# A change to a kernel

A Trainium2 kernel in raw Bass. Each change is traced through the code before it is run; then its result is given, and at the end why.

## The inputs

From the reference program:

~~~python
D_MODEL = 1024
BATCH = 1
SEQ = 512
DEPTH = 2
CHUNK = 64
N_A_LAYERS = DEPTH // 2
N_B_LAYERS = DEPTH - N_A_LAYERS
A_HEADS = 8
A_KEY_DIM = 128
A_VAL_DIM = D_MODEL // A_HEADS
A_FORGET_DIM = A_HEADS * A_KEY_DIM
A_IN_DIM = 2 * A_FORGET_DIM + 2 * D_MODEL
B_HEADS = 16
B_HEAD_DIM = D_MODEL // B_HEADS
B_DIM = B_HEADS * B_HEAD_DIM
B_PAST_CHUNKS = 8
B_BAND = (B_PAST_CHUNKS + 1) * CHUNK
REL_CLIP = 256
N_REL = REL_CLIP + CHUNK
FFN_DIM = -(-8 * D_MODEL // (3 * 256)) * 256
NORM_EPS = 1e-6
N_MOD = 6
MASK_VALUE = -1e30
MIN_FORGET = 1e-30
DEPTH_2 = 1
D_INNER = D_MODEL
M_WIDTH = D_INNER // 2
M_HEADS = 4
M_HEAD_DIM = M_WIDTH // M_HEADS
H_WIDTH = D_INNER - M_WIDTH
H_GROUPS = 8
HYENA_ORDER = 2
N_DIR = 2
CHUNK_2 = 128
FILTER_EMB = 33
FILTER_HIDDEN = 64
N_SIN = 3
DECAY_TARGET = 1e-2
FAST_DECAY_PCT = 0.3
SLOW_DECAY_PCT = 1.5
D_FF = 4 * D_MODEL
N_GATE = 2 * N_DIR * M_HEADS
EPS = 1e-6
OFF_MQ = 0
OFF_MK = OFF_MQ + M_WIDTH
OFF_HV = OFF_MK + M_WIDTH
def setup_inputs(seed=0):
    out = dict(first_inputs(seed))
    for name, value in second_inputs(seed + 1).items():
        if name != "x":
            out[name + "_2"] = value
    return out
def setup_inputs(seed=0):
    import zlib
    import numpy as np
    out = dict(_drawn_inputs(seed))
    spreads = {}
    factors = {'norm_mix': 6.774,
     'norm_ffn': 4.657,
     'a_out_norm': 7.838,
     'kv_norm': 8.0,
     'b_rel_bias': 2.927}
    for name, (base, spread) in spreads.items():
        noise = np.random.default_rng([zlib.crc32(name.encode()), seed]).standard_normal(out[name].shape)
        drawn = base * np.exp(spread * noise) if base else spread * noise
        out[name] = __import__('jax').numpy.asarray(drawn.astype(out[name].dtype))
    for name, factor in factors.items():
        out[name] = (out[name] * factor).astype(out[name].dtype)
    return out
~~~

## The kernel

This version passes the check below. Parts that the changes do not touch are left out, as marked.

~~~python
# ... lines 1 to 3 stand in the diff
from concourse import mybir
F32 = mybir.dt.float32
F32R = mybir.dt.float32r
I8 = mybir.dt.int8
ALU = mybir.AluOpType
ACT = mybir.ActivationFunctionType
AX = mybir.AxisListType
P = 128
SEQ = 512
D = 1024
KC = D // P
TB = SEQ // P
SLOT = 2048
A_HEADS = 8
B_HEADS = 16
HD = D // B_HEADS
REL_CLIP = 256
CHUNK = 64
FFN = 2816
M_HEADS = 4
# ... lines 24 to 30 left out
MASK_VALUE = -1e30
# ... lines 32 to 45 left out
MLP_CH = D_FF // P
FFN_G = FFN_CH // 2
MLP_G = MLP_CH // 2
# ... lines 49 to 54 stand in the diff
        for i in range(n):
            s.append(("W", label, i))
            s.extend([("M",)] * mods)
# ... lines 58 to 60 left out
    s.extend([("M",)] * M_DIRECT)
# ... lines 62 to 99 left out
PAIR_STEPS = 10
HEAD_START = [16, 35, 46, 58, 70, 90, 101, 114, 125]
def plan_heads():
    at = {}
# ... lines 104 to 137 left out
    places, before, last = [], [], {}
# ... lines 139 to 211 left out
PAIRS = B_HEADS // 2
NORM = {"mix0": 0, "ffn0": 9, "kv": 10, "ffn1": 11, "final": 12, "pre2": 13, "post2": 14, "mlp_pre2": 15, "mlp_post2": 16}
MAIN = {"mix0": 0, "ffn0": 1, "kv": 2, "ffn1": 3, "final": 4, "pre2": 5, "post2": 6, "mlp_pre2": 7, "mlp_post2": 8}
U_SPEC, U_MIX0, U_YA, U_FFN0, U_KV, U_MIX1, U_O, U_FFN1, U_PRE2 = 0, 8, 16, 24, 32, 40, 48, 52, 60
# ... lines 216 to 221 left out
MRING = 6
FROM_NORM = {"mix0": 0, "ffn0": 8, "kv": 16, "mix1": 24, "ffn1": 32, "pre2": 40, "mlp_pre2": 48}
def build(nc, A, stop=None):
    hi_ring, raw_ring = 2, 3
    ctx = ExitStack()
    with ctx:
        def sb(name, shape, dt=F32):
            return ctx.enter_context(nc.sbuf_tensor(name, shape, dt))
        def sem(name):
            return ctx.enter_context(nc.semaphore(name))
        bank = [ctx.enter_context(nc.psum_tensor(f"bank{i}", [P, SEQ], F32)) for i in range(8)]
# ... lines 233 to 242 left out
        macc = sb("macc", [P, MRING, 256])
# ... lines 244 to 246 left out
        onec = sb("onec", [P, 1])
        ident = sb("ident", [P, P])
# ... lines 249 to 252 left out
        scr = sb("scr", [P, 8, SEQ])
# ... lines 254 to 268 left out
        def view(ap, *dims):
            letters = "abcd"[:len(dims)]
            return ap.rearrange(f"p ({' '.join(letters)}) -> p {' '.join(letters)}", **dict(zip(letters, dims)))
        ar = Arena()
# ... lines 273 to 285 left out
        ar = Arena()
# ... lines 287 to 295 left out
        zf = scr[:, 2, :]
        ar = Arena()
        ff_s = view(ar(2 * SEQ), 2, SEQ)
        ff_h = view(ar(2 * SEQ), 2, SEQ)
        Facc = view(ar(KC * SEQ), KC, SEQ)
        ar = Arena()
# ... lines 302 to 312 stand in the diff
        ar = Arena()
        m_qk = view(ar(8 * SEQ), 8, SEQ)
        m_h = m_qk[:, 0:M_HEADS, :]
        m_v = view(ar(TB * HW), TB, HW)
        m_og = view(ar(M_HEADS * SEQ), M_HEADS, SEQ)
        m_w = view(ar(4 * 1280), 4, 1280)
        m_tri = view(ar(2 * P), 2, P)
        m_sel = view(ar(M_HEADS * P), M_HEADS, P)
# ... lines 321 to 333 left out
        ar = Arena(M_HEADS * SEQ)
# ... lines 335 to 343 left out
        raw_in = [sem(f"raw_in{i}") for i in range(raw_ring)]
        hi_done, lo_done = sem("hi_done"), sem("lo_done")
        m_hooked, m_pooled, m_step = sem("m_hooked"), sem("m_pooled"), sem("m_step")
        mod_sum, mod_col, acol_done = sem("mod_sum"), sem("mod_col"), sem("acol_done")
        product = sem("product")
        free = {"act": sem("out_free_act"), "dve": sem("out_free_dve")}
        gfree = {"act": sem("gram_free_act"), "dve": sem("gram_free_dve")}
        gram_ready = sem("gram_ready")
        vec_in, filt_in, x_in, mask_in, rel_in0, rel_in1, m_in = (
            sem(x) for x in ("vec_in", "filt_in", "x_in", "mask_in", "rel_in0", "rel_in1", "m_in"))
        rel_in = [rel_in0, rel_in1]
        rel_ready, mask_ready, taps_in = sem("rel_ready"), sem("mask_ready"), sem("taps_in")
        const_ready = sem("const_ready")
        cact_ready, lb_d, lb_e, lb_ready = sem("cact_ready"), sem("lb_d"), sem("lb_e"), sem("lb_ready")
        h_upd, sq_done, sq_add = sem("h_upd"), sem("sq_done"), sem("sq_add")
        n_col, n_root, n_diag, n_bc = (sem(x) for x in ("n_col", "n_root", "n_diag", "n_bc"))
        u_t, u_h, u_l = sem("u_t"), sem("u_h"), sem("u_l")
        g_h, g_l = sem("g_h"), sem("g_l")
        vlink, plink = sem("vlink"), sem("plink")
        f_red, f_sin, tap_done = sem("f_red"), sem("f_sin"), sem("tap_done")
        spec_ev = sem("spec_ev")
# ... lines 365 to 372 stand in the diff
            sem(x) for x in ("mg_q", "mg_e", "mg_l", "mg_rows", "mg_tr", "mg_cc", "mg_em"))
        ml_mb, ml_a, ml_w, ml_m, ml_s, ml_p, ml_num, ml_nev, ml_den, ml_rd, ml_bc, ml_h, ml_sq, ml_bf = (
            sem(x) for x in ("ml_mb", "ml_a", "ml_w", "ml_m", "ml_s", "ml_p", "ml_num", "ml_nev", "ml_den", "ml_rd",
                             "ml_bc", "ml_h", "ml_sq", "ml_bf"))
        ml_col, ml_root, ml_diag, ml_nbc, ml_y = (sem(x) for x in ("ml_col", "ml_root", "ml_diag", "ml_nbc", "ml_y"))
        sp_in = [sem("sp_in0"), sem("sp_in1")]
        hy_y, hy_sq, hy_rs, hy_rt, hy_n, hy_tr, hy_yf = (
            sem(x) for x in ("hy_y", "hy_sq", "hy_rs", "hy_rt", "hy_n", "hy_tr", "hy_yf"))
        out_done = sem("out_done")
        block = ctx.enter_context(nc.Block())
        def vcol(name, i=0):
            return vec[:, VEC[name][0] + i:VEC[name][0] + i + 1]
        def vcols(name):
            return vec[:, VEC[name][0]:VEC[name][1]]
# ... lines 387 to 393 stand in the diff
        def used(label, i):
            return USED[W_AT[(label, i)]]
        def released(n):
            names = {v: k for k, v in NORM.items()}
            if n not in names:
                return a_yd, n
            name = names[n]
            if name in ("final", "post2"):
                return h_upd, 8 if name == "final" else 16
            return u_t, FROM_NORM["mix1" if name == "kv" else name] + 8
        def finished(name, c):
            first = {"ffn0": "wo0", "kv": f"fo0_{FFN_G - 1}", "ffn1": "wo1", "final": f"fo1_{FFN_G - 1}", "post2": "wo2",
                     "mlp_post2": f"mout{MLP_G - 1}"}
            if name == "mix0":
                return x_in, 16
            if name in ("pre2", "mlp_pre2"):
                return h_upd, (0 if name == "pre2" else 8) + c + 1
# ... lines 411 to 416 stand in the diff
            return ap.rearrange("p (n two m) -> p n two m", two=2, m=m)[:, :, 0, :]
        def right_half(ap, m):
            return ap.rearrange("p (n two m) -> p n two m", two=2, m=m)[:, :, 1, :]
        @block.sync
        def _(sp):
            sp.dma_start(vec[:, :], A["vec"]).then_inc(vec_in, 16)
            sp.dma_start(f_w1[0:FE, :], A["filt_w1"]).then_inc(filt_in, 16)
            sp.dma_start(f_z[0:FE, :], A["filt_z"]).then_inc(filt_in, 16)
            sp.dma_start(f_w2[0:FH, :, :], A["filt_w23"]).then_inc(filt_in, 16)
            where = []
            w = m = 0
            for s, item in enumerate(STREAM):
                if s >= raw_ring:
# ... lines 430 to 436 stand in the diff
                if item[0] == "W":
                    src = A["wts"][W_SOURCE[w]]
                    where.append(("W", w))
                    w += 1
                else:
                    src = A["wts"][M_SOURCE + m]
                    where.append(("M", m))
                    m += 1
                sp.dma_start(raw[s % raw_ring][:, :], src).then_inc(raw_in[s % raw_ring], 16)
            sp.wait_ge(h_upd, 24)
            sp.dma_start(A["out"].rearrange("(c p) t -> p c t", p=P), H[:, :, :]).then_inc(out_done, 16)
            sp.wait_ge(out_done, 16)
        @block.gpsimd
        def _(pl):
            links = [0]
            def link(ins):
                ins.then_inc(plink, 1)
                links[0] += 1
                pl.wait_ge(plink, links[0])
            def sum_mods():
                pl.wait_ge(u_l, U_FFN0 + KC)
                for m in range(M_POOLED, NM):
                    s = M_STREAM[m]
                    src = raw[s % raw_ring]
# ... lines 461 to 465 left out
                    if m >= MRING:
                        pl.wait_ge(mod_sum, m - MRING + 1)
                    pl.tensor_tensor(macc[:, m % MRING, :], src[:, 0:256], src[:, 256:512], ALU.add).then_inc(m_pooled, 1)
            pl.memset(zcol[:, 0:1], 0.0).then_inc(const_ready, 1)
            pl.memset(zcol[:, 1:2], EPS).then_inc(const_ready, 1)
            pl.memset(onec[:, :], 1.0).then_inc(const_ready, 1)
            pl.memset(ones[:, :], 1.0).then_inc(const_ready, 1)
            pl.dma_start(f_w4[0:FH, :], A["filt_w4"]).then_inc(taps_in, 16)
            pl.dma_start(win, A["window"]).then_inc(taps_in, 16)
            pl.dma_start(f_bias[0:1, :], A["filt_bias"]).then_inc(taps_in, 16)
            pl.dma_start(ident[:, :], A["ident"]).then_inc(taps_in, 16)
            pl.dma_start(masks, A["masks"]).then_inc(mask_in, 16)
# ... lines 478 to 492 stand in the diff
            pl.wait_ge(m_in, 32)
            def mask_of(h):
# ... lines 495 to 502 left out
            for h in range(M_HEADS):
# ... lines 504 to 506 left out
                for d in range(2):
                    blocks = [m_w[:, 2 * (h % 2) + d, m_off[d][i]:] for i in range(TB)]
                    total = m_sum[:, d, :]
                    if d == 0:
# ... lines 511 to 513 left out
                        ins = pl.tensor_tensor(total[:, 3 * P:SEQ], total[:, 3 * P:SEQ], blocks[3][:, 0:P], ALU.add)
                    else:
# ... lines 516 to 518 left out
                        ins = pl.tensor_tensor(total[:, 0:P], total[:, 0:P], blocks[0][:, 0:P], ALU.add)
# ... lines 520 to 530 left out
        def _(pe):
# ... lines 532 to 541 left out
            def claim(n):
                if BEFORE[n] is not None:
# ... lines 544 to 547 left out
                pe.wait_ge(lo_done, w + 1)
                return w, w_hi[w % hi_ring], w_lo[w % hi_ring]
# ... lines 550 to 563 stand in the diff
                pe.wait_ge(cact_ready, 1)
                pe.wait_ge(raw_in[s % raw_ring], 16 * (s // raw_ring + 1))
                for j in range(2):
                    for k in range(KC):
                        c = k * 256 + j * P
                        mm = pe.matmul(bank[7][:, 2 * m + j:2 * m + j + 1], src[:, c:c + P], cact[:, k:k + 1],
                                       start=(k == 0), stop=(k == KC - 1))
                mm.then_inc(mod_sum, 1)
            def wait_u(count):
                pe.wait_ge(u_l, count)
# ... lines 574 to 638 left out
            def norm(name):
                n = NORM[name]
                pe.wait_ge(sq_add, 8 * (MAIN[name] + 1))
                if n:
                    pe.wait_ge(*released(n - 1))
# ... lines 644 to 647 left out
            for i in range(3):
                b = claim(i)
                if i == 0:
                    mm = pe.matmul(b[0:FH, :], f_w1[0:FE, :], f_z[0:FE, :], start=True, stop=True)
                else:
# ... lines 653 to 659 stand in the diff
                for t in range(TB):
                    for d in (0, 1):
                        n = FIRST[f"taps{o}"] + 2 * t + d
# ... lines 663 to 672 stand in the diff
                slot_four("spec", 2 * o, first, *sums,
                          (lambda k: (g_l, k + 1)) if o == 0 else (lambda k: (u_l, 4 + k + 1)))
# ... lines 675 to 678 left out
                for j in range(5):
                    b = claim(first + 4 + j)
                    sh, sl = difs if j else sums
                    for k in range(4):
                        pe.wait_ge(*((u_l, k + 1) if o == 0 else (g_l, 4 + k + 1)))
# ... lines 684 to 694 left out
            def pairs(h, step):
# ... lines 696 to 702 left out
                else:
                    pe.wait_ge(a_lvl, 8 * h + step - 1)
# ... lines 705 to 718 left out
            def head_out(h):
# ... lines 720 to 727 left out
                for t in range(TB):
                    pe.matmul(b[:, t * P:(t + 1) * P], v[:, t, :], a_p[:, h % 2, t, :], start=(t == 0), stop=False,
                              skip_group_check=True)
# ... lines 731 to 733 left out
                for t in (0, 1):
                    mm = pe.matmul(b[:, 256:512], v[:, t, :], a_off[:, 256 + t * 256:512 + t * 256], start=False, stop=(t == 1),
                                   skip_group_check=True)
# ... lines 737 to 777 left out
            def query_steps(i):
                w, hi, lo = weights("qq", i)
                banks = [claim(FIRST["qq"] + 2 * i + j) for j in range(2)]
                for k in range(KC):
                    wait_u(U_MIX1 + k + 1)
                    for j in range(2):
                        c = k * 256 + j * P
                        mm = three(banks[j][:, :], hi[:, c:c + P], lo[:, c:c + P], u_hi[:, k, :], u_lo[:, k, :],
                                   k == 0, k == KC - 1)
                        if k == KC - 1:
                            complete(mm, FIRST["qq"] + 2 * i + j, w if j else None)
                    yield
            def out_steps(i):
                w, hi, lo = weights("wo1", i)
                banks = [claim(FIRST["wo1"] + 2 * i + j) for j in range(2)]
                for k in range(KC):
                    pe.wait_ge(*o_ready(k))
                    oh, ol = (x[:, (G_O + k) % NG, :] for x in (g_hi, g_lo)) if k < 4 else (x[:, k, :] for x in (u_hi, u_lo))
                    for j in range(2):
                        c = k * 256 + j * P
                        mm = three(banks[j][:, :], hi[:, c:c + P], lo[:, c:c + P], oh, ol, k == 0, k == KC - 1)
                        if k == KC - 1:
                            complete(mm, FIRST["wo1"] + 2 * i + j, w if j else None)
                    yield
            def scores(g, j):
                if j == 0:
                    pe.wait_ge(*free_of(FIRST["qq"] + g))
                n = (j + 1) * P
                for h in (2 * g, 2 * g + 1):
                    e = pair_event(h, j)
                    if e >= 2:
                        pe.wait_ge(at_sc, e - 1)
                    r = (h % 2) * HD
# ... lines 811 to 868 stand in the diff
            norm("pre2")
            slot_std("mgate", 0, FIRST["mgate"], U_PRE2, nout=1)
            for i in range(4):
                slot_std("mqk", i, FIRST["mqk"] + 2 * i, U_PRE2)
                if i == 1:
                    pe.wait_ge(mg_rows, 1)
                    for what in range(2):
                        for d in range(2):
                            for j in range(TB):
                                c = (what * 8 + d * TB + j) * M_HEADS
                                rows = (gs if what == 0 else gt)[0:M_HEADS, d, j * P:(j + 1) * P]
# ... lines 880 to 990 left out
        def _(act):
# ... lines 992 to 1001 left out
            def ahead(label, i):
                feed(W_AT[(label, i)] + hi_ring - 1)
# ... lines 1004 to 1041 left out
            for o in (0, 1):
                for t in range(TB):
                    for x in (0, 1):
                        act.wait_ge(tap_done, 8 * o + 2 * t + x + 1)
                        src = tap[:, 2 * x + t % 2, :]
# ... lines 1047 to 1058 left out
                def spectrum(f):
# ... lines 1060 to 1068 left out
                    else:
# ... lines 1070 to 1072 left out
                        src, scale = (b[0:1, :], 1.0 / (2 * SEQ)) if f == 0 else (spec_ny[0:1, :], 1.0)
# ... lines 1074 to 1092 left out
            def do(events):
                for kind, h, step in events:
                    if kind == "columns":
                        root(1 + h)
                    if kind == "out":
                        step = PAIR_STEPS
# ... lines 1099 to 1139 left out
            def split_y(heads):
                for h in heads:
                    act.wait_ge(a_gated, h + 1)
                    act.wait_ge(product, used("g0", 3))
                    act.activation(u_hi[:, h, :], a_y[:, h, :], ACT.Copy).then_inc(u_h, 1)
# ... lines 1145 to 1148 left out
            def ffn(layer, ucount, gcount, sg):
                ahead_done = 0
                for g in range(FFN_G + 1):
                    if g < FFN_G:
                        for i in (2 * g, 2 * g + 1):
                            n = FIRST[f"fi{layer}_{i}"]
                            ahead(f"fi{layer}", i)
                            if i >= 2:
                                act.wait_ge(*free_of(FIRST[f"fi{layer}_{i - 2}"] + 1))
# ... lines 1158 to 1161 left out
                            act.activation(g_hi[:, (gcount + i) % NG, :], ff_h[:, i % 2, :], ACT.Copy).then_inc(g_h, 1)
# ... lines 1163 to 1174 left out
            for i in range(4):
                ahead("vv", i)
                if i % 2:
                    for j in range(TB):
                        evacuate(FIRST[f"vv{i // 2}"] + j, b_v[:, j, (i // 2) * 512:(i // 2 + 1) * 512])
            modulated("mix1", U_MIX1, SC1_1, SH1_1, lambda c: used("vv", 3))
            def queries(i):
                for c in (2 * i, 2 * i + 1):
# ... lines 1183 to 1224 stand in the diff
            root(NORM["ffn1"])
            modulated("ffn1", U_FFN1, SC2_1, SH2_1, lambda c: used("wo1", 3))
            ffn("1", U_FFN1, G_FFN1, FFN_CH)
            squares("final", H)
            root(NORM["final"])
            squares("pre2", H)
            root(NORM["pre2"])
# ... lines 1232 to 1241 left out
            act.activation(gt[0:M_HEADS], gt[0:M_HEADS], ACT.Exp, scale=-1.0).then_inc(mg_e, 1)
            act.wait_ge(mg_e, 1)
            act.activation(gt[0:M_HEADS], gt[0:M_HEADS], ACT.Ln, bias=onec[0:M_HEADS, 0:1]).then_inc(mg_l, 1)
            for i in range(4):
# ... lines 1246 to 1252 left out
                if i == 2:
                    act.wait_ge(mg_tr, 1)
                    act.wait_ge(mg_cc, 1)
                    act.activation(m_em, bank[7][:, 32:64], ACT.Exp, scale=-1.0).then_inc(mg_cc, 1)
# ... lines 1257 to 1264 left out
            def weights_of(h):
                for d in range(2):
                    act.wait_ge(ml_a, 2 * h + d + 1)
                    w = m_w[:, 2 * (h % 2) + d, :]
                    act.activation(w, w, ACT.Exp, scale=-1.0).then_inc(ml_w, 1)
# ... lines 1270 to 1370 left out
        def _(dve):
            links = [0]
            def link(ins):
                ins.then_inc(vlink, 1)
                links[0] += 1
                dve.wait_ge(vlink, links[0])
# ... lines 1377 to 1397 left out
            def ahead(label, i):
                feed(W_AT[(label, i)] + hi_ring - 1)
# ... lines 1400 to 1408 left out
            def add_square(name, c):
# ... lines 1410 to 1415 left out
                else:
                    dve.wait_ge(sq_add, 8 * k + c)
                    dve.tensor_tensor(ssum, ssum, sq[c % 2], ALU.add).then_inc(sq_add, 1)
# ... lines 1419 to 1430 left out
            def normalised(name, n, count, gain, shift=None):
# ... lines 1432 to 1434 left out
                def lower(c):
                    dve.wait_ge(u_h, count + c + 1)
                    hi = u_hi[:, c, :].bitcast(F32)
                    if shift is None:
                        ins = dve.tensor_tensor(u_lo[:, c, :], tn[c % 4], hi, ALU.subtract)
                    else:
                        ins = dve.scalar_tensor_tensor(u_lo[:, c, :], tn[c % 4], mcol(shift, c), hi, ALU.add, ALU.subtract)
                    ins.then_inc(u_l, 1)
                for c in range(KC):
                    if c >= 4:
                        dve.wait_ge(u_l, count + c - 3)
# ... lines 1446 to 1454 left out
            def residual(first, c, gate, before):
# ... lines 1456 to 1458 left out
                dve.scalar_tensor_tensor(H[:, c, :], b[:, :], mcol(gate, c), H[:, c, :], ALU.mult, ALU.add).then_inc(free["dve"], 1)
            def sum_mod(m, k):
                s = M_STREAM[m]
                src, acc = raw[s % raw_ring], macc[:, m % MRING, :]
                if k == 0:
                    dve.wait_ge(cact_ready, 1)
                    dve.wait_ge(raw_in[s % raw_ring], 16 * (s // raw_ring + 1))
                    if m >= MRING:
# ... lines 1467 to 1473 stand in the diff
            dve.wait_ge(const_ready, 4)
            dve.tensor_tensor(lbt[:, 0, :], vcols("a_lb"), vcols("a_lb"), ALU.subtract).then_inc(lb_d, 1)
            dve.wait_ge(lb_e, 1)
            link(dve.reciprocal(lbt[:, 2, :], lbt[:, 1, :]))
            link(dve.tensor_tensor(lbt[:, 3, :], lbt[:, 1, :], lbt[:, 2, :], ALU.mult))
            link(dve.tensor_tensor(lbt[:, 4, :], lbt[:, 3, :], lbt[:, 3, :], ALU.subtract))
            link(dve.tensor_scalar(lbt[:, 5, :], lbt[:, 4, :], -1.0, 1.0, ALU.mult, ALU.add))
            link(dve.tensor_scalar(lbt[:, 6, :], lbt[:, 5, :], -1.0, None, ALU.mult))
            for i in range(3):
                a, k, r, s = (f_a[0:FH, x, :] for x in (1, 2, 0, 3))
                dve.tensor_scalar(a, read(i)[0:FH, :], vcol("filt_b", i)[0:FH], vcol("filt_fr", i)[0:FH],
                                  ALU.add, ALU.mult).then_inc(free["dve"], 1)
                dve.wait_ge(*free_of(i))
                link(dve.tensor_scalar(k, a, 1.0 / TWO_PI, ROUND, ALU.mult, ALU.add))
                link(dve.tensor_scalar(k, k, -ROUND, None, ALU.add))
# ... lines 1489 to 1494 stand in the diff
                    src = tap[:, 2 * x + t % 2, :]
                    if o == x:
                        lower_g(4 * o + t, src)
                    else:
                        lower_u(4 * o + t, 4 * o + t, src)
            for o in (0, 1):
                for t in range(TB):
# ... lines 1502 to 1508 left out
                    dve.tensor_tensor(tap[:, t % 2, :], f_tf, f_tb, ALU.add).then_inc(tap_done, 1)
# ... lines 1510 to 1634 left out
            add_square("kv", KC - 1)
            factors(NORM["kv"])
            take_mods(MODS_KV)
            modulated("kv", NORM["kv"], U_KV, KSC, KSH)
            for label in ("kk", "vv"):
                for i in range(4):
                    ahead(label, i)
# ... lines 1642 to 1693 stand in the diff
                for c in (2 * i, 2 * i + 1):
                    residual("wo1", c, G1_1, free_of(FIRST[f"fo0_{FFN_G - 1}"] + c))
# ... lines 1696 to 1698 left out
            factors(NORM["ffn1"])
            modulated("ffn1", NORM["ffn1"], U_FFN1, SC2_1, SH2_1)
# ... lines 1701 to 1703 left out
            dve.wait_ge(n_bc, NORM["final"] + 1)
# ... lines 1705 to 1712 left out
            def outer_taps(n, c, count):
# ... lines 1714 to 1717 left out
                dve.scalar_tensor_tensor(y[:, 0:SEQ - 1], b[:, 1:SEQ], vec[:, w + 40 + c:w + 40 + c + 1], y[:, 0:SEQ - 1],
                                         ALU.mult, ALU.add).then_inc(free["dve"], 1)
# ... lines 1720 to 1724 left out
            rows = [x[0:M_HEADS] for x in (gi, gf, gt, gs)]
# ... lines 1726 to 1802 left out
            for o in (0, 1):
# ... lines 1804 to 1809 left out
                for f in range(4):
# ... lines 1811 to 1827 left out
                    ins = dve.tensor_tensor(ys, ab, ba, ALU.add)
# ... lines 1829 to 1913 left out
W_SOURCE, PACKED = [], []
# ... lines 1915 to 1919 left out
M_SOURCE = len(PACKED)
def pack(inputs):
# ... lines 1922 to 1962 left out
    kv = f["kv_w"]
# ... lines 1964 to 1970 left out
    def rows(w, g):
        return by_rows(w[256 * g:256 * (g + 1)], 2)
    def slot(label, i):
# ... lines 1974 to 1992 left out
        src = {"wo0": f["a_w_out"][0], "kk": kv[:, :D], "qq": f["b_w_q"][0], "wo1": f["b_w_o"][0], "mqk": w2, "mo": w2[:, 3072:],
# ... lines 1994 to 2030 left out
def kernel(**inputs):
# ... lines 2032 to 2035 left out
    arrays, A = {}, {}
    for name, a in pack(inputs).items():
        a = np.ascontiguousarray(a)
        arrays[f"in_{name}"] = a
        A[name] = nc.dram_tensor(f"in_{name}", a.shape, mybir.dt.from_np(a.dtype), kind="ExternalInput").ap()
    A["out"] = nc.dram_tensor("out", (D, SEQ), F32, kind="ExternalOutput").ap()
# ... lines 2042 to 2044 left out
~~~

## The check

Each version is built for the chip and then run in the instruction-level simulator with its race detector on. The run must end, and the outputs must be finite and agree with the reference within bounds. A version can fail by a data race, a semaphore race, a deadlock, NaN or inf, wrong values, a read of memory that it has not written, or a refusal by the build. The simulator fills memory that was never written with NaN and refuses most reads of bytes that still belong to an earlier tile.

## Change 1, to the kernel above

~~~diff
--- before.py
+++ after.py
@@ -1,3 +1,4 @@
+import itertools
 import math
 from contextlib import ExitStack
 import concourse.bass as bass
@@ -49,6 +50,7 @@
 M_DIRECT = 8
 M_HOOKED = 12
 M_POOLED = M_DIRECT + M_HOOKED
+M_STEPPED = [1, 3, 5, 7, *range(M_DIRECT, M_POOLED)]
 def plan_stream():
     s = []
     def w(label, n, mods=0):
@@ -302,11 +304,11 @@
         b_k = view(ar(KC * SEQ), KC, SEQ)
         b_q = view(ar(KC * SEQ), KC, SEQ)
         b_v = view(ar(TB * D), TB, D)
-        b_T = view(ar(2 * SEQ), 2, SEQ)
-        b_off = [0, 128, 384, 768]
-        b_s = [ar(1280), ar(1280), macc[:, :, :].rearrange("p a b -> p (a b)")[:, 0:1280]]
-        pt_row, pt_words = 384, 3 * 384 + SEQ
-        b_pt = [scr[:, :, :].rearrange("p a b -> p (a b)")[:, x * pt_words:(x + 1) * pt_words] for x in (0, 1)]
+        b_short = [view(ar(768), 768) for _ in range(4)]
+        b_long = [macc[:, :, :].rearrange("p a b -> p (a b)")[:, x * SEQ:(x + 1) * SEQ] for x in range(3)] + [ar(SEQ)]
+        b_off = [0, 128, 384]
+        b_pt = view(scr[:, 0:4, :].rearrange("p a b -> p (a b)"), 2, 2, SEQ)
+        b_T = scr[:, 4:8, :]
         b_mx = ar(16)
         b_sm = ar(16)
         b_rc = ar(16)
@@ -365,8 +367,8 @@
         spec_out = [sem("spec_out0"), sem("spec_out1")]
         a_keys, a_qf, a_lvl, a_os, a_yd, a_gated = (sem(x) for x in ("a_keys", "a_qf", "a_lvl", "a_os", "a_yd", "a_gated"))
         sg_done = sem("sg_done")
-        at_s, at_sc, at_mx, at_e, at_p, at_tr, at_pt, at_o = (
-            sem(x) for x in ("at_s", "at_sc", "at_mx", "at_e", "at_p", "at_tr", "at_pt", "at_o"))
+        at_s, at_sc, at_mx, at_e, at_p, at_tr, at_pt, at_v = (
+            sem(x) for x in ("at_s", "at_sc", "at_mx", "at_e", "at_p", "at_tr", "at_pt", "at_v"))
         cv_y, cv_q, tr_done, tr_ev = (sem(x) for x in ("cv_y", "cv_q", "tr_done", "tr_ev"))
         ml_sum = sem("ml_sum")
         mg_q, mg_e, mg_l, mg_rows, mg_tr, mg_cc, mg_em = (
@@ -387,7 +389,7 @@
         def mcol(v, c):
             return modc[:, v * KC + c:v * KC + c + 1]
         def summed(m):
-            return (m_hooked, m - M_DIRECT + 1) if m < M_POOLED else (m_pooled, m - M_POOLED + 1)
+            return (m_hooked, M_STEPPED.index(m) + 1) if m < M_POOLED else (m_pooled, m - M_POOLED + 1)
         def free_of(n):
             who, value = FREES[n]
             return free[who], value
@@ -411,6 +413,10 @@
             return free_of(FIRST[first[name]] + c)
         def pair_event(h, j):
             return 8 * (h // 2) + 2 * j + h % 2
+        def score_tile(h, j):
+            return b_long[h % 4] if j == TB - 1 else b_short[h % 4][:, b_off[j]:b_off[j] + (j + 1) * P]
+        def score_col(h, j):
+            return pair_event(h, j) % 16
         def o_ready(pc):
             return (g_l, G_O + pc + 1) if pc < 4 else (u_l, U_O + pc - 3)
         def left_half(ap, m):
@@ -430,7 +436,7 @@
                     kind, n = where[s - raw_ring]
                     if kind == "W":
                         sp.wait_ge(lo_done, n + 1)
-                    elif n < M_DIRECT:
+                    elif n < M_DIRECT and n not in M_STEPPED:
                         sp.wait_ge(mod_sum, n + 1)
                     else:
                         sp.wait_ge(*summed(n))
@@ -478,15 +484,15 @@
             pl.wait_ge(mask_in, 16)
             pl.tensor_copy(a_mask, masks.rearrange("p (l t) -> p l t", l=NLEV)).then_inc(mask_ready, 1)
             sum_mods()
-            pl.wait_ge(*finished("kv", KC - 1))
+            pl.wait_ge(u_l, U_MIX1 + KC)
             for h in range(B_HEADS):
-                if h >= 2:
-                    pl.wait_ge(at_sc, pair_event(h - 2, TB - 1) + 1)
-                pl.dma_start(b_T[:, h % 2, :], A["rel"][h]).then_inc(rel_in[h % 2], 16)
+                if h >= 4:
+                    pl.wait_ge(at_sc, pair_event(h - 4, TB - 1) + 1)
+                pl.dma_start(b_T[:, h % 4, :], A["rel"][h]).then_inc(rel_in[h % 2], 16)
                 if h % 2:
                     for g in (h - 1, h):
                         pl.wait_ge(rel_in[g % 2], 16 * (g // 2 + 1))
-                        pl.memset(b_T[0:CHUNK, g % 2, SEQ - CHUNK:SEQ], MASK_VALUE).then_inc(rel_ready, 1)
+                        pl.memset(b_T[0:CHUNK, g % 4, SEQ - CHUNK:SEQ], MASK_VALUE).then_inc(rel_ready, 1)
             pl.wait_ge(*finished("final", KC - 1))
             pl.dma_start(m_tri, A["tri"]).then_inc(m_in, 16)
             pl.dma_start(m_sel[0:M_HEADS, :, :], A["sel"]).then_inc(m_in, 16)
@@ -550,14 +556,16 @@
             def mods(w):
                 for m in range(M_DIRECT, NM):
                     if M_BEFORE[m] == w:
-                        pe.wait_ge(*summed(m))
                         for sums, vectors in MOD_POINTS:
                             if sums == m:
                                 pe.wait_ge(mod_col, vectors)
-                        for j in range(2):
-                            mm = pe.matmul(bank[7][:, 2 * m + j:2 * m + j + 1],
-                                           macc[:, m % MRING, j * P:(j + 1) * P], onec[:, :], start=True, stop=True)
-                        mm.then_inc(mod_sum, 1)
+                        mod_columns(m)
+            def mod_columns(m):
+                pe.wait_ge(*summed(m))
+                for j in range(2):
+                    mm = pe.matmul(bank[7][:, 2 * m + j:2 * m + j + 1],
+                                   macc[:, m % MRING, j * P:(j + 1) * P], onec[:, :], start=True, stop=True)
+                mm.then_inc(mod_sum, 1)
             def direct_mod(m):
                 s = M_STREAM[m]
                 src = raw[s % raw_ring]
@@ -653,7 +661,9 @@
                     pe.wait_ge(f_sin, i)
                     mm = pe.matmul(b[0:FH, :], f_w2[0:FH, i - 1, :], f_h[0:FH, i - 1, :], start=True, stop=True)
                 complete(mm, i)
-                direct_mod(i)
+                if i:
+                    mod_columns(2 * i - 1)
+                direct_mod(2 * i)
             pe.wait_ge(f_sin, 3)
             pe.wait_ge(taps_in, 16 * 4)
             for o in (0, 1):
@@ -663,10 +673,12 @@
                         b = claim(n)
                         c = (2 * d + o) * HW
                         complete(pe.matmul(b[:, :], f_h[0:FH, 2, t * P:(t + 1) * P], f_w4[0:FH, c:c + HW], start=True, stop=True), n)
-                    if o == 0:
-                        direct_mod(3 + t)
-                if o == 0:
-                    direct_mod(7)
+                    if o == 0 and t == 0:
+                        mod_columns(5)
+                    if o == 0 and t == 1:
+                        direct_mod(6)
+                    if o == 0 and t == 2:
+                        mod_columns(7)
                 first = FIRST[f"spec{o}"]
                 sums = (g_hi, g_lo) if o == 0 else (u_hi[:, 4:8, :], u_lo[:, 4:8, :])
                 difs = (u_hi[:, 0:4, :], u_lo[:, 0:4, :]) if o == 0 else (g_hi, g_lo)
@@ -811,58 +823,57 @@
                     pe.matmul(bank[2 + h % 2][:, 0:n], b_q[r:r + HD, g, j * P:n], b_k[r:r + HD, g, 0:n],
                               start=True, stop=True).then_inc(at_s, 1)
             def turn(h, j):
-                n = 4 * h + j
-                pe.wait_ge(at_p, n + 1)
-                if n >= 2:
-                    pe.wait_ge(at_pt, n - 1)
+                e = pair_event(h, j)
+                pe.wait_ge(at_p, e + 1)
+                if e >= 2:
+                    pe.wait_ge(at_pt, e - 1)
                 for i in range(j + 1):
-                    c = b_off[j] + i * P
-                    mm = pe.transpose(bank[4 + j % 2][:, i * P:(i + 1) * P], b_s[h % 3][:, c:c + P], ident[:, :])
+                    mm = pe.transpose(bank[4 + h % 2][:, i * P:(i + 1) * P], score_tile(h, j)[:, i * P:(i + 1) * P], ident[:, :])
                 mm.then_inc(at_tr, 1)
-            def weighted(g):
-                pe.wait_ge(at_pt, 8 * (g + 1))
-                if g >= 2:
+            def weighted(g, j):
+                pe.wait_ge(at_pt, pair_event(2 * g + 1, j) + 1)
+                if j == 0 and g >= 2:
                     pe.wait_ge(*o_ready(g - 2))
-                for i in range(TB):
+                for i in range(j + 1):
                     for x in (0, 1):
                         h = 2 * g + x
-                        c = i * pt_row + i * P
-                        mm = pe.matmul(bank[6 + g % 2][x * HD:(x + 1) * HD, i * P:SEQ], b_v[:, i, h * HD:(h + 1) * HD],
-                                       b_pt[x][:, c:c + SEQ - i * P], start=(i == 0), stop=(i == 3), skip_group_check=True)
-                mm.then_inc(at_o, 1)
+                        mm = pe.matmul(bank[6 + g % 2][x * HD:(x + 1) * HD, j * P:(j + 1) * P], b_v[:, i, h * HD:(h + 1) * HD],
+                                       b_pt[:, x, j % 2, i * P:(i + 1) * P], start=(i == 0), stop=(i == j))
+                mm.then_inc(at_v, 1)
             for step in query_steps(0):
                 pass
             pe.wait_ge(mod_col, NVMOD)
             pe.wait_ge(*released(NORM["kv"]))
             pe.wait_ge(*free_of(FIRST["vv1"] + 3))
-            steps = query_steps(1)
+            queries = [query_steps(i) for i in range(1, 4)]
+            outs = [out_steps(i) for i in range(4)]
+            fill = {}
+            for n in range(24):
+                fill[(n // TB - 2, n % TB)] = queries[n // KC]
             for j in range(TB):
-                scores(0, j)
-                next(steps)
-            for g in range(PAIRS):
-                if g in (1, 3):
-                    steps = query_steps(2 + g // 2)
-                if g == 6:
-                    steps = out_steps(0)
+                fill[(4, j)] = outs[0]
+            for g in (5, 6, 7):
+                fill[(g, 2)] = outs[0]
+            for at in ((6, 0), (6, 1), (6, 3), (7, 0), (7, 1), (7, 3)):
+                fill[at] = outs[1]
+            for g in range(-2, PAIRS):
                 for j in range(TB):
-                    turn(2 * g, j)
-                    if g + 1 < PAIRS:
-                        scores(g + 1, j)
-                    if g < 5 or g == 6:
-                        next(steps)
-                if g in (0, 2, 4):
-                    assert next(steps, None) is None
-                for j in range(TB):
-                    turn(2 * g + 1, j)
-                    if g == 7 and j < 2:
-                        next(steps)
-                weighted(g)
-            for step in steps:
+                    if g >= 0:
+                        turn(2 * g, j)
+                        turn(2 * g + 1, j)
+                    if g + 2 < PAIRS:
+                        scores(g + 2, j)
+                    if (g, j) == (6, 0):
+                        pe.wait_ge(at_sc, 4 * B_HEADS)
+                    if (g, j) in fill:
+                        next(fill[(g, j)])
+                    if (g, j) in ((-1, 3), (1, 3), (3, 3)):
+                        assert next(fill[(g, j)], None) is None
+                    if TB * g + j >= 1:
+                        weighted((TB * g + j - 1) // TB, (j - 1) % TB)
+            weighted(PAIRS - 1, TB - 1)
+            for step in itertools.chain(*outs):
                 pass
-            pe.wait_ge(at_sc, 4 * B_HEADS)
-            for i in range(1, 4):
-                for step in out_steps(i):
-                    pass
             norm("ffn1")
             ffn("1", U_FFN1, G_FFN1)
             norm("final")
@@ -1183,42 +1194,42 @@
                     evacuate(FIRST["qq"] + c, b_q[:, c, :])
             def exponentials(g, j):
                 for h in (2 * g, 2 * g + 1):
-                    x = 4 * (h % 4) + j
+                    x = score_col(h, j)
                     act.wait_ge(at_mx, pair_event(h, j) + 1)
-                    s = b_s[h % 3][:, b_off[j]:b_off[j] + (j + 1) * P]
-                    act.activation(s, s, ACT.Exp, bias=b_mx[:, x:x + 1], accum_out=b_sm[:, x:x + 1]).then_inc(at_e, 1)
+                    act.activation(score_tile(h, j), score_tile(h, j), ACT.Exp, bias=b_mx[:, x:x + 1],
+                                   accum_out=b_sm[:, x:x + 1]).then_inc(at_e, 1)
             def turned_weights(h, j):
-                act.wait_ge(at_tr, 4 * h + j + 1)
-                if h >= 2:
-                    act.wait_ge(at_o, h // 2)
-                a = (h % 2) * pt_words + j * P
-                rows = scr[:, :, :].rearrange("p a b -> p (a b)")[:, a:a + (j + 1) * pt_row]
-                src = bank[4 + j % 2][:, 0:(j + 1) * P].rearrange("p (i q) -> p i q", q=P)
-                act.activation(rows.rearrange("p (i r) -> p i r", r=pt_row)[:, :, 0:P], src, ACT.Copy).then_inc(at_pt, 1)
-            ahead("qq", 0)
-            queries(0)
-            ahead("qq", 1)
-            for j in range(TB):
-                exponentials(0, j)
-            for g in range(PAIRS):
-                for j in range(TB):
-                    turned_weights(2 * g, j)
-                    if g + 1 < PAIRS:
-                        exponentials(g + 1, j)
-                if g in (0, 2, 4):
-                    queries(1 + g // 2)
-                if g in (1, 3):
-                    ahead("qq", 2 + g // 2)
-                if g == 5:
-                    ahead("wo1", 0)
-                for j in range(TB):
-                    turned_weights(2 * g + 1, j)
-                act.wait_ge(at_o, g + 1)
+                act.wait_ge(at_tr, pair_event(h, j) + 1)
+                if TB * (h // 2) + j >= 2:
+                    act.wait_ge(at_v, TB * (h // 2) + j - 1)
+                act.activation(b_pt[:, h % 2, j % 2, 0:(j + 1) * P], bank[4 + h % 2][:, 0:(j + 1) * P],
+                               ACT.Copy).then_inc(at_pt, 1)
+            def upper_o(g):
+                act.wait_ge(at_v, TB * (g + 1))
                 if g < 4:
                     act.activation(g_hi[:, (G_O + g) % NG, :], bank[6 + g % 2][:, :], ACT.Copy).then_inc(g_h, 1)
                 else:
                     act.wait_ge(product, used("qq", 3))
                     act.activation(u_hi[:, g, :], bank[6 + g % 2][:, :], ACT.Copy).then_inc(u_h, 1)
+            ahead("qq", 0)
+            queries(0)
+            ahead("qq", 1)
+            feeds = {(0, 2): ("qq", 2), (2, 2): ("qq", 3), (4, 2): ("wo1", 0)}
+            for g in range(-2, PAIRS):
+                for j in range(TB):
+                    if g >= 0:
+                        turned_weights(2 * g, j)
+                        turned_weights(2 * g + 1, j)
+                    if g >= 1 and j == 1:
+                        upper_o(g - 1)
+                    e = TB * (g + 2) + j - 1
+                    if 0 <= e < TB * PAIRS:
+                        exponentials(e // TB, e % TB)
+                    if (g, j) in feeds:
+                        ahead(*feeds[(g, j)])
+                    if (g, j) in ((-1, 3), (1, 3), (3, 3)):
+                        queries((g + 3) // 2)
+            upper_o(PAIRS - 1)
             for i in range(4):
                 ahead("wo1", i)
                 squares("ffn1", H, (2 * i, 2 * i + 1))
@@ -1467,7 +1478,7 @@
                         dve.wait_ge(mod_sum, m - MRING + 1)
                     dve.tensor_scalar(acc, src[:, 0:256], cact[:, 0:1], None, ALU.mult).then_inc(m_step, 1)
                 else:
-                    dve.wait_ge(m_step, (KC - 1) * (m - M_DIRECT) + k)
+                    dve.wait_ge(m_step, (KC - 1) * M_STEPPED.index(m) + k)
                     ins = dve.scalar_tensor_tensor(acc, src[:, k * 256:(k + 1) * 256], cact[:, k:k + 1], acc, ALU.mult, ALU.add)
                     ins.then_inc(m_hooked if k == KC - 1 else m_step, 1)
             dve.wait_ge(vec_in, 16)
@@ -1489,6 +1500,10 @@
                 link(dve.scalar_tensor_tensor(r, k, -TWO_PI_HI, a, ALU.mult, ALU.add))
                 link(dve.scalar_tensor_tensor(r, k, -(TWO_PI - TWO_PI_HI), r, ALU.mult, ALU.add))
                 dve.tensor_scalar(s, r, 3.1415925, -3.1415925, ALU.min, ALU.max).then_inc(f_red, 1)
+                for x in range(KC):
+                    sum_mod(2 * i + 1, x)
+            for x in range(KC):
+                sum_mod(7, x)
             dve.wait_ge(taps_in, 16 * 4)
             def lower_taps(o, t):
                 for x in (0, 1):
@@ -1642,52 +1657,48 @@
             take_mods(MODS_ALL)
             modulated("mix1", NORM["kv"], U_MIX1, SC1_1, SH1_1)
             ahead("qq", 0)
+            def scaled(g, j):
+                n = (j + 1) * P
+                y = SEQ - n
+                for h in (2 * g, 2 * g + 1):
+                    if j == 0:
+                        dve.wait_ge(rel_ready, h + 1)
+                    dve.wait_ge(at_s, pair_event(h, j) + 1)
+                    if h >= 4:
+                        dve.wait_ge(at_tr, pair_event(h - 4, j) + 1)
+                    dve.scalar_tensor_tensor(score_tile(h, j), bank[2 + h % 2][:, 0:n], HD ** -0.5, b_T[:, h % 4, y:y + n],
+                                             ALU.mult, ALU.add).then_inc(at_sc, 1)
             def maxima(g, j):
                 for h in (2 * g, 2 * g + 1):
-                    x = 4 * (h % 4) + j
+                    x = score_col(h, j)
                     dve.wait_ge(at_sc, pair_event(h, j) + 1)
-                    dve.tensor_reduce(b_mx[:, x:x + 1], b_s[h % 3][:, b_off[j]:b_off[j] + (j + 1) * P], AX.X, ALU.max,
-                                      negate=True).then_inc(at_mx, 1)
-            def scaled(g):
-                for j in range(TB):
-                    n = (j + 1) * P
-                    for h in (2 * g, 2 * g + 1):
-                        if j == 0:
-                            dve.wait_ge(rel_ready, h + 1)
-                        dve.wait_ge(at_s, pair_event(h, j) + 1)
-                        if h >= 3:
-                            dve.wait_ge(at_tr, 4 * (h - 3) + j + 1)
-                        y = SEQ - P - j * P
-                        dve.scalar_tensor_tensor(b_s[h % 3][:, b_off[j]:b_off[j] + n], bank[2 + h % 2][:, 0:n], HD ** -0.5,
-                                                 b_T[:, h % 2, y:y + n], ALU.mult, ALU.add).then_inc(at_sc, 1)
-                    if j:
-                        maxima(g, j - 1)
-                maxima(g, TB - 1)
-            def normalise(h):
-                x = 4 * (h % 4)
-                dve.wait_ge(at_e, pair_event(h, TB - 1) + 1)
-                link(dve.reciprocal(b_rc[:, x:x + 4], b_sm[:, x:x + 4]))
-                for j in range(TB):
-                    s = b_s[h % 3][:, b_off[j]:b_off[j] + (j + 1) * P]
-                    dve.tensor_scalar(s, s, b_rc[:, x + j:x + j + 1], None, ALU.mult).then_inc(at_p, 1)
+                    dve.tensor_reduce(b_mx[:, x:x + 1], score_tile(h, j), AX.X, ALU.max, negate=True).then_inc(at_mx, 1)
+            def normalise(g, j):
+                x = score_col(2 * g, j)
+                dve.wait_ge(at_e, pair_event(2 * g + 1, j) + 1)
+                link(dve.reciprocal(b_rc[:, x:x + 2], b_sm[:, x:x + 2]))
+                for h in (2 * g, 2 * g + 1):
+                    x = score_col(h, j)
+                    dve.tensor_scalar(score_tile(h, j), score_tile(h, j), b_rc[:, x:x + 1], None, ALU.mult).then_inc(at_p, 1)
             def lower_o(g):
                 if g < 4:
                     lower_g(G_O + g, bank[6 + g % 2][:, :])
                 else:
                     lower_u(U_O + g - 4, g, bank[6 + g % 2][:, :])
-            scaled(0)
             ahead("qq", 1)
-            for g in range(PAIRS):
-                normalise(2 * g)
-                normalise(2 * g + 1)
-                if g + 1 < PAIRS:
-                    scaled(g + 1)
-                if g in (1, 3):
-                    ahead("qq", 2 + g // 2)
-                if g == 5:
-                    ahead("wo1", 0)
-                if g:
-                    lower_o(g - 1)
+            feeds = {(0, 2): ("qq", 2), (2, 2): ("qq", 3), (4, 2): ("wo1", 0)}
+            for g in range(-2, PAIRS):
+                for j in range(TB):
+                    if g + 2 < PAIRS:
+                        scaled(g + 2, j)
+                        maxima(g + 2, j)
+                    e = TB * (g + 2) + j - 1
+                    if 0 <= e < TB * PAIRS:
+                        normalise(e // TB, e % TB)
+                    if g >= 1 and j == 1:
+                        lower_o(g - 1)
+                    if (g, j) in feeds:
+                        ahead(*feeds[(g, j)])
             lower_o(PAIRS - 1)
             for i in range(4):
                 ahead("wo1", i)
~~~

### Trace

1. Hunks in order.
 - `M_STEPPED` holds mods 1, 3, 5, 7 and 8 to 19.
 - Attention buffers become `b_short`, `b_long`, `b_pt` in scr[0:4] and `b_T` in scr[4:8].
 - `at_o` becomes `at_v`.
 - `summed`, `score_tile`, `score_col` and the SP release condition change.
 - Pool loads `b_T` later, with four slots.
 - PE gets `mod_columns`, and the direct mods are halved.
 - PE attention is rescheduled per (g, j), on banks 2 to 7.
 - ACT and DVE attention follow that schedule.
 - DVE runs `sum_mod` for 1, 3, 5, 7 inside the filter phase.

2. Space. Removed arena words: 1024 + 2·1280 = 3584. Added: 4·768 + 512 = 3584, so later arena views do not move. `b_long` takes 3·512 = 1536 words, exactly 6·256 of `macc`. `b_short` offsets 0, 128, 384 end at 384 + 384 = 768. scr splits into 4 rows for `b_pt` (2·2·512) and 4 for `b_T`. `view(ar(768), 768)` gives "p (a) -> p a", a trivial group. Nothing printed forbids it.

3. Stepped mods, counts. Does `m_hooked` still count correctly? DVE order is 1, 3, 5, 7, then the hooks from 8, which is the index order. Mod 1 gives `m_hooked` 1, mod 7 gives 4, mod 8 gives 5. Each mod adds 7 to `m_step`, and step k waits for 7·index + k: mod 3 at k = 1 waits for 8, reached by mod 1's seven and its own first. PE raises `mod_sum` in the order 0; 1, 2; 3, 4; 5; 6; 7, so thresholds m + 1 keep their meaning. Slot reuse: mod 7 uses slot 1 and waits `mod_sum` ≥ 2, which is mod 1 consumed. Mod 9 uses slot 3 and waits ≥ 4, mod 3 consumed. Both close.

4. Can the filter phase deadlock? With the direct items consecutive in the stream, raw slot for mod 3 needs `mod_sum` 1, for mod 4 needs `m_hooked` 1, for mod 5 needs `mod_sum` 3, for mod 6 `m_hooked` 2, for mod 7 `mod_sum` 5. DVE issues `f_red` for trip i before `sum_mod(2i+1)`, so PE's `f_sin` wait is fed. PE trip 1 does mod 1 and direct 2; trip 2 does mod 3 and direct 4, making `mod_sum` 5 before the taps. DVE's mod 5 and mod 7 then finish and DVE goes on to evacuate taps. PE's mods 5 and 7 sit after tap products and wait only on those DVE sums. No cycle. `onec` is covered: DVE passed `const_ready` 4 before any `m_hooked`.

5. Bank 7. Each column group in `mod_columns` and `direct_mod` is finished before the next starts, so clearing written-bits of the bank loses nothing. Later reads wait on `mod_sum`, in lines left out.

6. `macc` and scr ownership. Head 0's j = 3 tile now overwrites `macc`. DVE has passed `take_mods(MODS_ALL)` first; its inner wait is not printed, but it needs the columns of all mods, hence completed `macc` reads. Pool now loads `b_T` into scr after `pl.wait_ge(u_l, U_MIX1 + KC)`, that is 40, when every mix1 lower half is written; each waits `u_h`, so ACT's part of mix1 is over too. At the far end, `squares("ffn1", ...)` comes after `upper_o(7)`, which waits `at_v` 32, and after residuals that follow all `scaled` on DVE. The old overwrite risk closes there.

7. `b_T` ring. h = 4 waits `at_sc` ≥ pair_event(0,3)+1 = 7, h = 5 waits 8; h = 15 waits pair_event(11,3)+1 = 48. Slots h % 4 match the reader. `rel_in[h % 2]` never has two loads in flight, because odd h waits for both. DVE's `scaled(0)` and `scaled(1)` need only `rel_ready` 4, and h = 4 needs only `scaled(0)`.

8. Number steps t = 4g + j, from −8 to 31. At t PE does turn(t), scores(t+8), weighted(t−1). DVE does scaled(t+8), maxima(t+8), normalise(t+7). ACT does turned_weights(t), exponentials(t+7). `scaled(t+8)` waits `at_tr` for head h−4, which is turn(t), issued earlier in that same PE step. turn(t) needs normalise(t), done at DVE step t−7. turned_weights(t) waits `at_v` ≥ t−1, weighted(t−2), issued at PE step t−1. No wait points forward. First trip: t = −8 has scores(0,0) only. Last: weighted(7,3) follows the loop.

9. WAR per buffer. Banks 2 and 3: `at_sc` e−1 covers event e−2 on the same bank. Banks 4 and 5: `at_pt` e−1 likewise. `b_pt[x][j % 2]`: `at_v` covers weighted(t−2). Columns e % 16 repeat after eight steps: maxima(t+8) follows normalise(t), which waited `at_e`; the next sums write waits `at_mx`, behind the earlier linked reciprocal. `reciprocal` over x:x+2 starts even, at most 14. All counters rise in `pair_event` order.

10. Values. Bank 4 + x holds key block i against query block j, and `weighted` sums `b_v[:, i]` over i ≤ j into columns j. The old offset SEQ−P−jP equals SEQ−n. Two groups (x = 0, 1) are open together without `skip_group_check`, on partitions 0–63 and 64–127. The Trainium skill's PSUM page makes the cleared region bank × quadrant, so the two are independent, and later starts clear bits, not finished columns. Would the group check object? Each group now keeps one region from start to stop; that check is not printed.

11. Bank 6/7 turnover. weighted(g,0) waits `o_ready(g−2)`; DVE's lower half waits ACT's upper half, which waits `at_v` 4(g−1) for that group. Within a group nothing reads the bank early.

12. Queries and outputs. query 1 fills g = −2, −1, query 2 fills 0, 1, query 3 fills 2, 3; ACT evacuates at (−1,3), (1,3), (3,3). scores(2,0) at PE (0,0) needs chunk 2, evacuated at ACT (−1,3). Weight feeds: qq3 at (0,2), slot of qq1 used by (−1,3); wo1_0 at (2,2), qq2 used by (1,3); wo1_1 at (4,2), qq3 used by (3,3). PE needs them at (2,0), (4,0), (6,0).

13. outs[0]: k = 3 at (4,3) needs `lower_o(3)` from DVE (4,1), fed by weighted(3,3) at PE (4,0); k = 6 at (7,2) needs `lower_o(6)` at (7,1). outs[1] starts at (6,0) after `at_sc` 64, the last scores having been issued at (5,3). The chain finishes outs[0] before outs[1], so product order holds. Which banks wo1_1 claims is in lines left out; the kept `at_sc` guard fits banks 2 and 3.

14. Weighing. No printed line yields a fault. The riskiest new access is ACT's write of `b_pt` in two alternating slots, closed by `act.wait_ge(at_v, TB * (h // 2) + j - 1)`. Residual doubt lies with the unseen bank plan for outs[1] and the group check. The forecast is a pass.

Verdict before the run: it passes the check (chance of passing: 80 in 100).

### Result

The version passed the check. It also gave the right result on a Trainium2 chip.

## Why change 1 passed

A near version failed with a data race:

~~~text
RaceCondition: Single-core race (core 0)
WRITE(scr) without proper synchronization with prior op READ(scr) which is DVE instruction #835, but this WRITE is only synchronized with DVE instructions through #833. The current op is SDMA packets on SWDGE queue 0 (qPoolDynamic) engines 0,1,2,3,4,5,6,7,8,9,10,11,12,13,14,15 (#5 on engine 0).
[cut]
~~~

From that version to this one:

~~~diff
--- before.py
+++ after.py
@@ -485,5 +485,5 @@
             pl.tensor_copy(a_mask, masks.rearrange("p (l t) -> p l t", l=NLEV)).then_inc(mask_ready, 1)
             sum_mods()
-            pl.wait_ge(*released(NORM["kv"]))
+            pl.wait_ge(u_l, U_MIX1 + KC)
             for h in range(B_HEADS):
                 if h >= 4:
~~~

The change puts `b_T = scr[:, 4:8, :]`, so Pool's `pl.dma_start(b_T[:, h % 4, :], A["rel"][h])` now writes `scr`. The line that keeps this right is `pl.wait_ge(u_l, U_MIX1 + KC)`.

The near version waited on `released(NORM["kv"])`, which returns `u_t, FROM_NORM["mix1" ...] + 8`, that is `u_t` at 32. After `u_t`, DVE still runs `lower(c)` in `normalised`, which reads `tn[c % 4]` and only then raises `u_l`. The message fits: the DMA was ordered after DVE through #833, while #835 still read `scr`. Likely #835 is one of those lower-half reads; where `tn` lies is not printed.

The passing wait asks for `U_MIX1 + KC` = 40 + 8 = 48 on `u_l`. Each increment rides on the lower instruction itself, so 48 means all eight reads of mix1 are finished. Each also waited on `u_h`, which covers ACT's upper halves. Later loads wait for `at_sc` of head h − 4 before reusing a `b_T` slot.

The rule, that a DMA may overwrite a buffer that DVE reads only once the DMA's engine knows the last reader finished, comes from the code and the message.

The trace in hindsight. The forecast was right. Step 6 decided it: it tied the new `b_T` load to the wait on `u_l` and to the finished lower halves, though it did not name `tn`, the likely read at risk, and step 14 named `b_pt` as the riskiest access.

Two false steps. Step 6 gives the wait as 40, but `U_MIX1` alone is 40, so the wait is for 48; a count of 40 is reached when kv's lower halves end, before any of mix1's. Step 8, "t = −8 has scores(0,0) only". `fill[(-2, 0)]` is `queries[0]`, so PE also runs a query step there, as step 12 has it; the order is unharmed.

The other counts hold on recount: 3584 words, `m_step` 8, the `at_sc` thresholds 7, 8 and 48 for reuse of the `b_T` slots, `at_sc` 64.

Steps 5, 6 and 13 leaned on left-out lines. The pass settles the group check in step 10 and shows no race from the bank claims of step 13.

To carry over. When a DMA destination moves into a shared scratch buffer, find the last instruction that still reads the old contents and check that what the DMA waits for covers that instruction's completion, not only an earlier stage's counter.
